# A change to a kernel

A Trainium2 kernel in raw Bass. Each change is traced through the code before it is run; then its result is given, and at the end why.

## The inputs

From the reference program:

~~~python
D_MODEL = 1024
BATCH = 1
SEQ = 1024
DEPTH = 1
D_MIX = D_MODEL
M_HEADS = 4
M_DH = 96
M_W = M_HEADS * M_DH
M_CHUNK = 64
M_CONV = 4
A_HEADS = 6
A_KV = 2
A_DH = 64
A_W = A_HEADS * A_DH
A_KVW = A_KV * A_DH
WINDOW = 128
S_HEADS = 4
S_DH = 64
S_W = S_HEADS * S_DH
S_BLOCK = 128
EPS = 1e-6
SPLITS = (M_W, M_W, M_HEADS, M_HEADS, M_W,
          A_W, A_KVW, A_KVW, A_W,
          S_W, S_W, S_W, S_W)
N_IN = int(sum(SPLITS))
OFFSETS = tuple(int(o) for o in np.cumsum(SPLITS)[:-1])
DEPTH_2 = 2
N_EVEN = (DEPTH_2 + 1) // 2
N_ODD = DEPTH_2 // 2
NSA_HEADS = 8
HEAD_DIM = 64
KV_GROUPS = 2
HEADS_PER_GROUP = NSA_HEADS // KV_GROUPS
N_BRANCH = 3
CMP_BLOCK = 32
CMP_STRIDE = 16
CMP_HIDDEN = 128
SEL_BLOCK = 64
SEL_TOPK = 8
WINDOW_2 = 512
Q_BLOCK = 128
FORCE_BONUS = 1e4
NEG = -1e30
POOL_WIDTH = D_MODEL // 2
POOL_WINDOWS = (2, 4, 8, 16)
POOL_GROUPS = len(POOL_WINDOWS)
POOL_GROUP_DIM = POOL_WIDTH // POOL_GROUPS
NSA_WIDTH = NSA_HEADS * HEAD_DIM
CONV_WIDTH = 31
def setup_inputs(seed=0):
    out = dict(first_inputs(seed))
    for name, value in second_inputs(seed + 1).items():
        if name != "x":
            out[name + "_2"] = value
    return out
def setup_inputs(seed=0):
    import zlib
    import numpy as np
    out = dict(_drawn_inputs(seed))
    spreads = {}
    factors = {'g_post': 2.948,
     'm_conv_b': 6.396,
     'm_b_i': 64.0,
     'm_norm_g': 4.623,
     'm_skip': 7.615,
     'a_sinks': 43.937,
     'cmp_pos_k_2': 29.645,
     'conv_b_pw1_2': 6.078,
     'conv_b_dw_2': 3.332,
     'conv_ln_b_2': 6.388,
     'conv_b_pw2_2': 3.951,
     'cmp_pos_v_2': 3.131}
    for name, (base, spread) in spreads.items():
        noise = np.random.default_rng([zlib.crc32(name.encode()), seed]).standard_normal(out[name].shape)
        drawn = base * np.exp(spread * noise) if base else spread * noise
        out[name] = __import__('jax').numpy.asarray(drawn.astype(out[name].dtype))
    for name, factor in factors.items():
        out[name] = (out[name] * factor).astype(out[name].dtype)
    return out
~~~

## The kernel

This version passes the check below. Parts that the changes do not touch are left out, as marked.

~~~python
import concourse.bass as bass
from concourse import mybir
from contextlib import ExitStack
F32 = mybir.dt.float32
F32R = mybir.dt.float32r
ALU = mybir.AluOpType
ACT = mybir.ActivationFunctionType
AX = mybir.AxisListType
P = 128
S = 1024
D = 1024
KC = D // P
TB = S // P
# ... lines 14 to 16 left out
BIGF = 3e38
M_H, M_D, M_CONV = 4, 96, 4
# ... lines 19 to 27 left out
VGW = M_W + 2 * M_H
N_H, N_G, N_D = 8, 2, 64
N_CMP = 63
FF = 2816
FC = FF // P
CONV_W = 31
GC = 256
G_N = FF // GC
G_T = 3 * G_N
SLOT = KC * VGW
(V_C, V_BMOD, V_GPRE, V_GPOST, V_MIX, V_FFN, V_BPW1, V_BDW, V_LNG, V_LNB, V_BPW2) = (
    0, 8, 32, 40, 48, 64, 80, 96, 104, 112, 120)
V_WDW, V_FINAL = 128, 376
V_CW, V_CB, V_NG, V_SKIP, V_PS = 384, 400, 404, 408, 412
V_POS = 416
N_COLS = 448
class Signals:
    pass
class Unit:
    pass
def build(nc, x, c, w_mod, b_mod, g_pre, g_post, w_in, m_conv_w, m_conv_b, m_wq, m_wk, m_b_i, m_b_f,
          m_norm_g, m_skip, a_sinks, w_out, mix_norm_2, ffn_norm_2, nsa_w_in_2, cmp_pos_k_2,
          cmp_pos_v_2, cmp_k_w1_2, cmp_k_w2_2, cmp_v_w1_2, cmp_v_w2_2, pool_w_2, pool_scale_2,
          mix_w_out_2, conv_w_pw1_2, conv_b_pw1_2, conv_w_dw_2, conv_b_dw_2, conv_ln_g_2,
# ... lines 52 to 81 stand in the diff
        def part(a, shape=None, parts=P):
            n = 1
            for s_ in shape:
                n *= s_
            v = big[0:parts, a:a + n]
            if len(shape) == 2:
                return v.rearrange("p (a b) -> p a b", a=shape[0])
            if len(shape) == 3:
                return v.rearrange("p (a b c) -> p a b c", a=shape[0], b=shape[1])
            return v
        mod_sum = part(KC * D, (3 * D,))
        az = part(0, (3, S))
        sz = part(3072, (2, S))
# ... lines 95 to 100 left out
        first_rows = part(16384, (4, S))
# ... lines 102 to 112 left out
        mrow = part(21908, (3, TB), 4)
        mst = part(21932, (4, TB, M_H))
        second_rows = ht[:, 4:8, :]
# ... lines 116 to 142 stand in the diff
        sg = part(16624, (S,))
# ... lines 144 to 148 left out
        s.small_in = sem("small_in")
# ... lines 150 to 174 left out
        s.g_out = sem("g_out")
# ... lines 176 to 186 left out
        s.e_done = sem("e_done")
# ... lines 188 to 190 left out
        s.exp_done = sem("exp_done")
        s.o_free = sem("o_free")
# ... lines 193 to 214 left out
        s.ht_ready = sem("ht_ready")
# ... lines 216 to 221 stand in the diff
        s.cmp_h2 = sem("cmp_h2")
        s.cmp_copied = sem("cmp_copied")
# ... lines 224 to 232 left out
        g_free = [sem("g_free0"), sem("g_free1")]
# ... lines 234 to 274 left out
        J_OUT = J_IN2 + 4 + 4 + 4
        J_NIN = J_OUT + 8
# ... lines 277 to 280 left out
        def n_slope(h):
            return 2.0 ** (-(h + 1))
        def unit(kind, i, h, q, k, w, v, dist=None, slope=1.0, gate=None, g=0, first=True, last=True):
            un = Unit()
            un.kind, un.i, un.h, un.q, un.k, un.w, un.v = kind, i, h, q, k, w, v
            un.dist, un.slope, un.gate, un.g = dist, slope, gate, g
            un.block = ("swa", "stick").index(kind) * TB + i if kind in ("swa", "stick") else 2 * TB + i
            un.first, un.last = first, last
            return un
        def rows_of(half):
            return slice(64 * half, 64 * half + 64)
        swa_units, stick_units, nsa_units = [], [], []
        for i in range(TB):
            for h in range(A_H):
# ... lines 295 to 297 left out
                swa_units.append(unit(
                    "swa", i, h, aq[rows_of(half), c_, P * i:P * i + P], ak[rows_of(half), P * b0:P * b0 + w], w,
                    lambda b, b0=b0, half=half: av[:, b0 + b, 64 * half:64 * half + 64],
                    swa_bias[:, 256 * h + 256 - w:256 * h + 256], 1.0))
            for h in range(S_H):
                half, c_ = h % 2, h // 2
                w = P * (i + 1)
# ... lines 305 to 331 stand in the diff
        N_PAR = 21
        N_F, N_PW = (0, FC + KC), FC
        N_A = (0, FC)
        N_DOWN = (8, 8 + 8 * G_N)
        LAST = 1 + 3 * (G_N - 1) + 1
        POOL_CONV, PE_CONV = (0, 3), 5
        VECTOR_CONV = [n for n in range(KC) if n not in POOL_CONV and n != PE_CONV]
# ... lines 339 to 347 stand in the diff
            def load(dst, src, arrived):
                sp.dma_start(dst, src).then_inc(arrived, 16)
# ... lines 350 to 352 left out
            def rows(v, n, w=P):
# ... lines 354 to 376 left out
            load(r3[28:32, :], pool_scale_2[0].rearrange("(a b) -> a b", b=P), s.par_in)
            for i, pos in enumerate((cmp_pos_k_2, cmp_pos_v_2)):
                load(r4[16 * i:16 * i + 16, :], pos[0].rearrange("(i two) d -> i (two d)", two=2), s.par_in)
# ... lines 380 to 387 stand in the diff
                for dst, src in pairs:
                    load(dst, src, w_ready[t % 2])
            def joined(t, src, pieces):
                w, at, pairs = tile_of(t, KC, sum(n for _, n in pieces)), 0, []
# ... lines 392 to 482 left out
        def _(pe):
# ... lines 484 to 551 left out
            def attention(units, n0, lag):
                N = len(units)
                for i in range(N + lag + 1):
                    if i < N:
                        un, n = units[i], n0 + i
                        if i >= 2:
                            pe.wait_ge(s.l_done, n - 1)
                        for a in range(0, un.w, 512):
                            e = min(512, un.w - a)
                            last = mm(ps[:, 1024 * (n % 2) + a:1024 * (n % 2) + a + e], un.q, un.k[:, a:a + e],
                                      start=True, stop=True)
                        last.then_inc(s.s_done, 1)
                    if 0 <= i - lag < N:
                        un, n = units[i - lag], n0 + i - lag
                        pe.wait_ge(s.e_done, n + 1)
                        if n >= 1:
                            pe.wait_ge(s.pt_copied, n)
                        row = weights_row(n)
                        for a in range(0, un.w, P):
                            e = min(P, un.w - a)
                            last = pe.transpose(ps[0:e, 2048 + a:2048 + a + P], row[:, a:a + e], ident[:, :])
                        last.then_inc(s.pt_done, 1)
                    if i - lag - 1 >= 0:
                        un, n = units[i - lag - 1], n0 + i - lag - 1
                        pe.wait_ge(s.pt_copied, n + 1)
                        if un.block >= 2 and un.h == 0 and un.first:
                            pe.wait_ge(s.o_free, un.block - 1)
                        half, c_ = un.h % 2, un.h // 2
                        o = bank(6 + un.block % 2)[64 * half:64 * half + 64, P * c_:P * c_ + P]
                        blocks = (un.w + P - 1) // P
                        for b in range(blocks):
                            e = min(P, un.w - P * b)
                            last = mm(o, un.v(b), sc[0:e, 2 + n % 2, P * b:P * b + P],
                                      start=un.first and un.h < 2 and b == 0, stop=un.last and b == blocks - 1,
                                      skip_group_check=True)
                        last.then_inc(s.pv_done, 1)
# ... lines 588 to 692 left out
            def compressed_tokens(kv):
                for g in range(2):
                    pe.wait_ge(s.cmp_hid, 2 * kv + g + 1)
                    if kv:
# ... lines 697 to 705 stand in the diff
                t = T_NIN + at
# ... lines 707 to 712 left out
                else:
                    wide(t, 256, 0, P, 2, norm=2 if at == 0 else None)
                used()
                if at in (2, 5):
# ... lines 717 to 723 stand in the diff
            wp = slot(T_POOL)[:, 0:512].rearrange("p (g e) -> p g e", g=4)
# ... lines 725 to 859 left out
        def _(a):
            f = a.activation
            chained = [0]
            def chain(ins):
                chained[0] += 1
                ins.then_inc(s.act_chain, 1)
                a.wait_ge(s.act_chain, chained[0])
# ... lines 867 to 885 left out
            for k in range(KC):
                a.wait_ge(s.h_mul, k + 1)
                f(ht[:, k, :], ht[:, k, :], ACT.Identity, bias=misc[:, 16 + k:17 + k]).then_inc(s.h_ok, 1)
            def copy_out(j, jobs):
                for outs, m, per, stride, pieces, funcs, scale in jobs:
                    a.wait_ge(s.g_out, j + 1)
                    src = bank(2 * (j % 2), 2)[0:m, :]
                    for i, (o, func) in enumerate(zip(outs, funcs)):
                        piece = src
                        if per:
# ... lines 896 to 902 stand in the diff
                return j
            w8 = A_D ** -0.5
            cp = lambda o, fn=ACT.Copy, sc_=1.0, m=P: ([o], m, 0, 0, None, [fn], sc_)
            jobs = [cp(aq[:, i, :], sc_=w8) for i in range(3)]
# ... lines 907 to 914 left out
            def copy_pt(n, un):
# ... lines 916 to 919 left out
                blocks = (un.w + P - 1) // P
                f(sc[0:e, 2 + n % 2, 0:P * blocks], ps[0:e, 2048:2048 + P * blocks], ACT.Copy).then_inc(s.pt_copied, 1)
            def soft_attention(units, n0):
                N = len(units)
                for i in range(N + LAG):
                    if i < N:
                        un, n = units[i], n0 + i
# ... lines 927 to 934 stand in the diff
            def stick_attention(units, n0):
                N = len(units)
                for i in range(N + LAG_STICK):
                    if i < N:
                        un, n = units[i], n0 + i
                        a.wait_ge(s.s_done, n + 1)
                        if i >= 2:
                            a.wait_ge(s.e_done, n - 1)
# ... lines 943 to 994 left out
            f(mst[:, 3], mst[:, 2], ACT.Sqrt, bias=EPS, scale=1.0 / M_D).then_inc(s.ms_root, 1)
            stage(a, "mlstm_out")
            for k in range(KC):
                j = J_OUT + k
                copy_out(j, [cp(ht[:, k, :])])
                a.wait_ge(g_free[j % 2], j // 2 + 1)
                square(1, k, ht)
            root(1)
            stage(a, "y_1")
# ... lines 1004 to 1016 stand in the diff
                    a.wait_ge(s.cmp_h2, 2)
                for g in range(2):
                    f(hid[:, g, 0:N_CMP], ps[:, 2048 + 512 * g:2048 + 512 * g + N_CMP], ACT.Gelu_apprx_tanh,
                      bias=hbias[:, kv:kv + 1]).then_inc(s.cmp_hid, 1)
            for kv, pairs in enumerate((pairs_k, pairs_v)):
                j = J_NIN + kv
                a.wait_ge(s.g_out, j + 1)
                src = bank(2 * (j % 2), 2)
                for g in range(2):
                    rows = slice(64 * g, 64 * g + 64)
                    f(pairs[0:64, g, :], src[rows, :], ACT.Copy)
                    last = f(pairs[64:128, g, 0:S - 1], src[rows, 1:S], ACT.Copy)
                last.then_inc(g_free[j % 2], 1)
            hidden_values(0)
# ... lines 1031 to 1043 stand in the diff
                f(ht[:, 4 + g, :], ps[:, 2048 + 1024 * (g % 2):3072 + 1024 * (g % 2)], ACT.Copy,
                  scale=cols[:, V_PS + g:V_PS + g + 1]).then_inc(s.pool_copied, 1)
            stage(a, "mixer_turned")
            def product_squares(n, j0):
                for k in range(KC):
                    j = j0 + k
                    a.wait_ge(g_free[j % 2], j // 2 + 1)
# ... lines 1051 to 1111 left out
        def _(v):
# ... lines 1113 to 1115 left out
            def chain(ins):
                chained[0] += 1
                ins.then_inc(s.dve_chain, 1)
                v.wait_ge(s.dve_chain, chained[0])
# ... lines 1120 to 1136 left out
            v.tensor_copy(cols[:, :], ps[:, 0:N_COLS]).then_inc(s.cols_ok, 1)
            def turned(k):
                v.wait_ge(s.tr_done, k + 2)
# ... lines 1140 to 1146 stand in the diff
                w = slot(k)[:, 0:3 * D]
                if k == 0:
                    ts(mod_sum, w, misc[:, 8:9], None, mul).then_inc(s.w_used, 1)
                else:
                    v.wait_ge(s.w_used, k)
                    stt(mod_sum, w, misc[:, 8 + k:9 + k], mod_sum, mul, add).then_inc(s.w_used, 1)
# ... lines 1153 to 1160 left out
            def scaled(src, g0, dst, gains=cols, made=s.h_ok):
                for k in range(KC):
                    stt(dst[:, k, :], src[:, k, :], gains[:, g0 + k:g0 + k + 1], sc[:, 3, :], mul, mul).then_inc(made, 1)
# ... lines 1164 to 1167 left out
            def block_out(un, n):
# ... lines 1169 to 1226 stand in the diff
                    if 0 <= i - 1 < N:
                        divided(n0 + i - 1, units[i - 1])
                    e = i - LAG - 2
                    if e >= 0 and block_end(units, e):
                        block_out(units[e], n0 + e)
# ... lines 1232 to 1342 left out
            def first_added(k):
                chain(stt(ht[:, k, :], ht[:, k, :], misc[:, 48 + k:49 + k], sc[:, 3, :], mul, mul))
                tt(xt[:, k, :], xt[:, k, :], ht[:, k, :], add).then_inc(s.x_add, 1)
            added_and_squared(2, first_added)
            root(2)
            stage(v, "x_1")
# ... lines 1349 to 1368 stand in the diff
                def put(k):
                    j = j0 + k
                    v.wait_ge(s.g_out, j + 1)
                    src = bank(2 * (j % 2), 2)
                    if bias is None:
                        ins = tt(xt[:, k, :], src, xt[:, k, :], add)
                    else:
                        ins = stt(xt[:, k, :], src, cols[:, bias + k:bias + k + 1], xt[:, k, :], add, add)
# ... lines 1377 to 1382 stand in the diff
                t = T_F[l] + q
                v.wait_ge(w_ready[t % 2], i * 48 + arrives[t])
                raw = slot(t)[:, 0:KC * GC]
                v.tensor_copy(w_part[0][:, t % 2, :], raw).then_inc(s.w_hi, 1)
                v.wait_ge(s.w_hi, i * 6 + (G_T * l + q + 1))
                tt(w_part[1][:, t % 2, :], raw, w_part[0][:, t % 2, :].bitcast(F32), sub).then_inc(s.w_split, 1)
# ... lines 1389 to 1481 left out
        def _(g):
            chained = [0]
            def chain(ins):
                chained[0] += 1
                ins.then_inc(s.pool_chain, 1)
                g.wait_ge(s.pool_chain, chained[0])
# ... lines 1488 to 1540 left out
            g.iota(pw_rc, [[1, 16]], base=1, channel_multiplier=0, allow_small_or_imprecise_dtypes=True)\
                .then_inc(s.pw_made, 1)
# ... lines 1543 to 1549 stand in the diff
                w = 2 ** (gi_ + 1)
                src, step = u[:, gi_, :], 1
                for k in range(gi_ + 1):
                    dst = (ta, tb)[k % 2]
# ... lines 1554 to 1560 stand in the diff
                chain(g.tensor_tensor(u[:, gi_, 16:16 + S], src[:, 16:16 + S], u[:, gi_, 16:16 + S], ALU.subtract))
            g.nop().then_inc(s.pool_d, 1)
# ... lines 1563 to 1592 left out
    arrays, args = {}, []
# ... lines 1594 to 1597 left out
    for i, (shape, dtype) in enumerate(_OUTS):
# ... lines 1599 to 1603 left out
~~~

## The check

Each version is built for the chip and then run in the instruction-level simulator with its race detector on. The run must end, and the outputs must be finite and agree with the reference within bounds. A version can fail by a data race, a semaphore race, a deadlock, NaN or inf, wrong values, a read of memory that it has not written, or a refusal by the build. The simulator fills memory that was never written with NaN and refuses most reads of bytes that still belong to an earlier tile. The race detector takes semaphore waits and drains, with what follows from them, as order. Queue order serves between TensorE's matmuls and transposes, except in the row-tile case below; on another engine it does not order a compute instruction's write after an earlier compute instruction's read, whatever the distance. It also counts as data races, when nothing orders them, two engines on one PSUM bank and 32-partition quadrant, reads included; two matmuls from different row tiles of one tiling mode into one bank and quadrant; and two Pool instructions in which different Q7 cores both read or both write the same 16 partitions, the cores being counted from each operand's start partition. A wait on an engine's compute instruction covers its earlier compute instructions. Most reads of SBUF or PSUM bytes last written under another tensor's name are refused, padding included.

## Change 1, to the kernel above

~~~diff
--- before.py
+++ after.py
@@ -52,30 +52,47 @@
           conv_ln_b_2, conv_w_pw2_2, conv_b_pw2_2, ffn_w_gate_2, ffn_w_up_2, ffn_w_down_2,
           final_norm_2, out):
     with ExitStack() as ctx:
-        def sb(name, shape):
-            return ctx.enter_context(nc.sbuf_tensor(name, shape, F32))
+        base = (nc.sbuf_base + 31) // 32 * 32
+        ARENA = 212480
+        ctx.enter_context(nc.sbuf_tensor("arena", [P, ARENA // 4], F32))
+        def place(name, shape, offset, dtype=F32):
+            size = 4
+            for n in shape[1:]:
+                size *= n
+            assert offset + size <= ARENA, name
+            return nc.alloc_sbuf_tensor_at(name, shape, dtype, offset=base + offset)
         def sem(name):
             return ctx.enter_context(nc.semaphore(name))
-        xt = sb("xt", [P, KC, S])
-        ring = sb("ring", [P, 2, SLOT])
-        sc = sb("sc", [P, 4, S])
-        cols = sb("cols", [P, N_COLS])
-        ident = sb("ident", [P, P])
-        ones = sb("ones", [P, P])
-        with ExitStack() as other:
-            ht = other.enter_context(nc.sbuf_tensor("ht", [P, KC, S], F32))
-            big = other.enter_context(nc.sbuf_tensor("big", [P, FC * S], F32))
-            dists = other.enter_context(nc.sbuf_tensor("dists", [P, S + 640], F32))
-            tri = other.enter_context(nc.sbuf_tensor("tri", [P, P], F32))
-        h_part = [ctx.enter_context(nc.sbuf_tensor("h_" + part_, [P, KC, S], F32R)) for part_ in ("high", "low")]
-        w_part = [ctx.enter_context(nc.sbuf_tensor("w_" + part_, [P, 2, KC * GC], F32R)) for part_ in ("high", "low")]
-        act_part = [ctx.enter_context(nc.sbuf_tensor("act_" + part_, [P, 2, 2, S], F32R)) for part_ in ("high", "low")]
+        A_RING = 4 * KC * S
+        A_SC = A_RING + 4 * 2 * SLOT
+        A_SMALL = A_SC + 4 * 4 * S
+        A_MAIN = A_SMALL + 4352
+        A_BIG = A_MAIN + 4 * KC * S
+        A_DISTS = A_BIG + 4 * FC * S
+        xt = place("xt", [P, KC, S], 0)
+        qt = place("qt", [P, N_H, S], 0, F32R)
+        ring = place("ring", [P, 2, SLOT], A_RING)
+        sc = place("sc", [P, 4, S], A_SC)
+        cols = place("cols", [P, N_COLS], A_SMALL)
+        ident = place("ident", [P, P], A_SMALL + 1792)
+        ones = place("ones", [P, P], A_SMALL + 2304)
+        stat = place("stat", [P, 16, 4], A_SMALL + 2816)
+        misc = place("misc", [P, 288], A_SMALL + 3072)
+        ht = place("ht", [P, KC, S], A_MAIN)
+        big = place("big", [P, FC * S], A_BIG)
+        dists = place("dists", [P, S + 640], A_DISTS)
+        tri = place("tri", [P, P], A_DISTS + 4 * (S + 640))
+        kt = place("kt", [P, 8, S], A_BIG, F32R)
+        kc = place("kc", [P, 4, 64], A_BIG + 4 * 22240, F32R)
+        h_part = [place("h_" + part_, [P, KC, S], A_MAIN + 32768 * p_, F32R) for p_, part_ in enumerate(("high", "low"))]
+        w_part = [place("w_" + part_, [P, 2, KC * GC], A_MAIN + 65536 + 16384 * p_, F32R)
+                  for p_, part_ in enumerate(("high", "low"))]
+        act_part = [place("act_" + part_, [P, 2, 2, S], A_MAIN + 98304 + 16384 * p_, F32R)
+                    for p_, part_ in enumerate(("high", "low"))]
         PASSES = ((0, 0), (1, 0), (0, 1))
         swa_bias = dists[:, 0:256 * A_H]
         causal = dists[:, 0:S]
         band = dists[:, S:S + 640]
-        stat = sb("stat", [P, 16, 4])
-        misc = sb("misc", [P, 256])
         ps = ctx.enter_context(nc.psum_tensor("ps", [P, 4096], F32))
         def bank(b, n=1):
             return ps[:, 512 * b:512 * (b + n)]
@@ -116,27 +133,28 @@
         left = sc[:, 0:2, :]
         mkt = ht[0:M_D, 0:4, :]
         mk = ht[:, 4:7, :].rearrange("p a b -> p (a b)").rearrange("p (t h d) -> p t h d", t=TB, h=M_H)
-        nq = part(0, (4, S))
-        ks = part(6144, (S,))
-        kw = part(7168, (S,))
-        vs = part(8192, (TB, P))
-        vw = part(9216, (TB, P))
-        u = part(10240, (4, S + 16))
-        no = part(14400, (4, S))
-        pairs_k = part(14400, (2, S))
-        pairs_v = part(16448, (2, S))
-        tg = part(18496, (2, S))
-        ng = part(20544, (TB, 24))
-        kcmp = part(20736, (N_CMP + 1,))
-        vcmp = part(20800, (N_G, N_D), N_CMP)
-        hid = part(20928, (2, N_CMP + 1))
-        hbias = part(21056, (2,))
-        cdist = part(21060, (TB, N_CMP))
-        force = part(21568, (TB, 16))
-        imp = part(21696, (16 * 6,))
-        psum_p = part(21792, (2, 68))
-        w2s = misc[:, 64:192].rearrange("p (w d) -> p w d", w=2)
-        pw_rc = part(22064, (16,))
+        vs = part(8192, (TB, N_G, N_D + 1))
+        vw = part(9232, (TB, N_G, N_D + 1))
+        u = part(10272, (4, S + 16))
+        no = part(14432, (4, S))
+        pairs_k = part(14432, (2, S))
+        pairs_v = part(16480, (2, S))
+        tg = part(18528, (2, S))
+        ng = part(20576, (TB, 24))
+        vb = part(20768, (N_G, P))
+        hid = part(21024, (2, N_CMP + 1))
+        hbias = part(21152, (2,))
+        cdist = part(21156, (TB, N_CMP))
+        force = part(21664, (TB, 16))
+        imp = part(21792, (16 * 6,))
+        psum_p = part(21888, (2, 68))
+        pw_rc = part(22024, (16,))
+        den = part(22040, (4, 4))
+        flat_ht = ht[:, :, :].rearrange("p a b -> p (a b)")
+        crow = flat_ht[:, 2112:2624].rearrange("p (g n) -> p g n", g=2)
+        oacc = flat_ht[:, 2624:3648].rearrange("p (i n) -> p i n", i=2)
+        pt = sc[:, 2:4, :].rearrange("p a b -> p (a b)")
+        w2k, w2v = misc[:, 64:192], misc[:, 192:256]
         zp = part(0, (KC, S + CONV_W - 1))
         zc = part(8432, (KC, S))
         tap_diag = sc[:, :, :].rearrange("p a b -> p (a b)")[:, 0:CONV_W * P].rearrange("p (t n) -> p t n", t=CONV_W)
@@ -216,6 +234,20 @@
         s.ht_done = sem("ht_done")
         s.ht_copied = sem("ht_copied")
         s.pw_made = sem("pw_made")
+        s.x_spilled = sem("x_spilled")
+        s.x_back = sem("x_back")
+        s.q_high = sem("q_high")
+        s.k_high = sem("k_high")
+        s.n_scored = sem("n_scored")
+        s.n_biased = sem("n_biased")
+        s.n_exp = sem("n_exp")
+        s.c_exp = sem("c_exp")
+        s.c_normed = sem("c_normed")
+        s.n_turned = sem("n_turned")
+        s.n_copied = sem("n_copied")
+        s.n_summed = sem("n_summed")
+        s.o_taken = sem("o_taken")
+        s.o_made = sem("o_made")
         s.cmp_h1 = sem("cmp_h1")
         s.cmp_bias = sem("cmp_bias")
         s.cmp_hid = sem("cmp_hid")
@@ -305,27 +337,41 @@
                 stick_units.append(unit(
                     "stick", i, h, sq[rows_of(half), c_, P * i:P * i + P], sk[rows_of(half), c_, 0:w], w,
                     lambda b, h=h: sv[:, b, 64 * h:64 * h + 64]))
-            for kind in ("cmp", "win", "sel"):
-                for h in range(N_H):
-                    g, c_ = h // 4, h % 4
-                    cols_ = slice(64 * g, 64 * g + 64)
-                    q = nq[rows_of(g), c_, P * i:P * i + P]
-                    branch = ("cmp", "sel", "win").index(kind)
-                    args = dict(slope=n_slope(h), gate=ng[:, i, 3 * h + branch:3 * h + branch + 1], g=g,
-                                first=kind == "cmp", last=kind == "sel")
-                    if kind == "cmp":
-                        un = unit(kind, i, h, q, kcmp[rows_of(g), 0:N_CMP], N_CMP,
-                                  lambda b, g=g: vcmp[:, g, :], cdist[:, i, :], **args)
-                    elif kind == "win":
-                        b0 = max(0, i - 4)
-                        w = P * (i + 1 - b0)
-                        un = unit(kind, i, h, q, kw[rows_of(g), P * b0:P * b0 + w], w,
-                                  lambda b, b0=b0, cols_=cols_: vw[:, b0 + b, cols_], band[:, 640 - w:640], **args)
-                    else:
-                        w = P * (i + 1)
-                        un = unit(kind, i, h, q, ks[rows_of(g), 0:w], w,
-                                  lambda b, cols_=cols_: vs[:, b, cols_], tg[:, g, 0:w], **args)
-                    nsa_units.append(un)
+        def nsa_table():
+            units, banks, pieces, turns, rows = [], [0] * 4, 0, 0, 0
+            for i in range(TB):
+                for br, kind in enumerate(("cmp", "win", "sel")):
+                    for h in range(0, N_H, 4 if kind == "cmp" else 1):
+                        un = Unit()
+                        un.kind, un.br, un.i, un.h, un.g, un.n = kind, br, i, h, h // 4, len(units)
+                        un.b0 = max(0, i - 4) if kind == "win" else 0
+                        un.blocks = 2 if kind == "cmp" else i + 1 - un.b0
+                        un.w = 256 if kind == "cmp" else P * un.blocks
+                        wide = 2 if i >= 4 else 1
+                        bank_ = (un.n * wide) % 4
+                        un.at = 512 * bank_
+                        un.bank_free = max(banks[bank_:bank_ + wide])
+                        banks[bank_:bank_ + wide] = [un.n + 1] * wide
+                        un.first, un.last = un.h % 4 == 0, kind == "cmp" or un.h % 4 == 3
+                        un.pieces = [(a, min(4, un.blocks - a)) for a in range(0, un.blocks, 4)]
+                        un.piece = pieces
+                        pieces += len(un.pieces)
+                        un.row = rows
+                        rows += kind != "cmp"
+                        units.append(un)
+            last_of = [max(un.n for un in units if un.i == i) for i in range(TB)]
+            turn_of = []
+            for step in range(len(units) + 8):
+                if 0 <= step - 2 < len(units):
+                    units[step - 2].turn = turns
+                    turns += len(units[step - 2].pieces)
+                if step - 6 in last_of:
+                    turn_of.append(turns)
+                    turns += 1
+            soft = [un for un in units if un.kind != "cmp"]
+            return units, soft, last_of, turn_of
+        nsa_units, nsa_soft, nsa_last, nsa_turn = nsa_table()
+        N_NSA = len(nsa_units)
         N_SWA = len(swa_units)
         N_FIRST = N_SWA + len(stick_units)
         LAG, LAG_STICK = 2, 3
@@ -339,9 +385,10 @@
         H_MUL = {0: 0, 3: 8, 5: 16, 6: 24}
         H_OK = {0: 0, 2: 8, 3: 16, 4: 24, 5: 32, 6: 40, 7: 48}
         def weights_row(n):
-            return (first_rows if n < N_FIRST else second_rows)[:, n % 4, :]
+            return first_rows[:, n % 4, :]
         def block_end(units, i):
             return i == len(units) - 1 or units[i + 1].i != units[i].i
+        x_kept = nc.dram_tensor("x_kept", [P, KC, S], F32)[:, :, :]
         block = ctx.enter_context(nc.Block())
         @block.sync
         def _(sp):
@@ -380,8 +427,9 @@
             load(misc[0:4, 0:1], m_b_i[0].rearrange("(h o) -> h o", o=1), s.small_in)
             load(misc[0:4, 1:2], m_b_f[0].rearrange("(h o) -> h o", o=1), s.small_in)
             load(misc[:, 2:8], a_sinks[0:1, :].to_broadcast([P, A_H]), s.small_in)
-            load(w2s[:, 0, :], cmp_k_w2_2[0], s.small_in)
-            load(w2s[:, 1, :], cmp_v_w2_2[0], s.small_in)
+            load(w2k[:, 0:64], cmp_k_w2_2[0], s.small_in)
+            load(w2k[:, 64:128], cmp_k_w2_2[0], s.small_in)
+            load(w2v, cmp_v_w2_2[0], s.small_in)
             def tile(t, *pairs):
                 if t >= 2:
                     sp.wait_ge(*freed(t))
@@ -697,9 +745,9 @@
                         pe.wait_ge(s.cmp_copied, g + 1)
                     o = (3584, 3136)[g]
                     if kv == 0:
-                        last = mm(ps[0:64, o:o + N_CMP], w2s[:, 0, :], hid[:, g, 0:N_CMP], start=True, stop=True)
+                        last = mm(ps[:, o:o + N_CMP], w2k, hid[:, g, 0:N_CMP], start=True, stop=True)
                     else:
-                        last = mm(ps[0:N_CMP, o:o + 64], hid[:, g, 0:N_CMP], w2s[:, 1, :], start=True, stop=True)
+                        last = mm(ps[0:N_CMP, o:o + 64], hid[:, g, 0:N_CMP], w2v, start=True, stop=True)
                     last.then_inc(s.cmp_h2, 1)
             sums_made = 0
             for at, kind in enumerate(NIN_TILES):
@@ -717,7 +765,71 @@
                     compressed_tokens(at // 5)
             assert j[0] == J_MIX
             stage(pe, "mixer_in")
-            attention(nsa_units, N_FIRST, LAG)
+            def n_scores(un):
+                if un.bank_free:
+                    pe.wait_ge(s.n_biased, un.bank_free)
+                for r in range(4 if un.kind == "cmp" else 1):
+                    q = qt[:, un.h + r, P * un.i:P * un.i + P]
+                    if un.kind == "cmp":
+                        for part_ in range(2):
+                            last = mm(ps[:, un.at + 64 * r:un.at + 64 * r + 64], q, kc[:, 2 * part_ + un.g, :],
+                                      start=part_ == 0, stop=part_ == 1)
+                    else:
+                        for a in range(0, un.w, 512):
+                            e, k0 = min(512, un.w - a), P * un.b0 + a
+                            for part_ in range(2):
+                                last = mm(ps[:, un.at + a:un.at + a + e], q,
+                                          kt[:, 4 * (un.br - 1) + 2 * part_ + un.g, k0:k0 + e],
+                                          start=part_ == 0, stop=part_ == 1)
+                last.then_inc(s.n_scored, 1)
+            def n_turns(un):
+                if un.kind == "cmp":
+                    pe.wait_ge(s.c_normed, 2 * un.i + un.g + 1)
+                    row = crow[:, un.g, :]
+                else:
+                    pe.wait_ge(s.n_exp, un.row + 1)
+                    row = ht[:, 4 + un.row % 4, :]
+                for m, (a, blocks) in enumerate(un.pieces):
+                    t = un.turn + m
+                    if t >= 2:
+                        pe.wait_ge(s.n_copied, t - 1)
+                    for b in range(blocks):
+                        last = pe.transpose(ps[:, 2048 + 512 * (t % 2) + P * b:2048 + 512 * (t % 2) + P * b + P],
+                                            row[:, P * (a + b):P * (a + b) + P], ident[:, :])
+                    last.then_inc(s.n_turned, 1)
+            def n_values(un):
+                o = bank(6 + un.g)
+                if un.first and un.i + un.br:
+                    pe.wait_ge(s.o_taken, 2 * (3 * un.i + un.br - 1) + un.g + 1)
+                for m, (a, blocks) in enumerate(un.pieces):
+                    pe.wait_ge(s.n_copied, un.turn + m + 1)
+                    for b in range(blocks):
+                        weights = pt[:, 512 * ((un.piece + m) % 4) + P * b:512 * ((un.piece + m) % 4) + P * b + P]
+                        if un.kind == "cmp":
+                            last = mm(o[:, P * b:P * b + P], weights, vb[:, un.g, :], start=b == 0, stop=True,
+                                      skip_group_check=True)
+                        else:
+                            r, at = un.h % 4, a + b
+                            last = mm(o[:, 65 * r:65 * r + 65], weights, (vw, vs)[un.br - 1][:, un.b0 + at, un.g, :],
+                                      start=r == 0 and at == 0, stop=at == un.blocks - 1, skip_group_check=True)
+                    last.then_inc(s.n_summed, 1)
+            def n_heads(i):
+                t = nsa_turn[i]
+                pe.wait_ge(s.o_made, i + 1)
+                pe.wait_ge(s.n_copied, t - 1)
+                for c_ in range(4):
+                    last = pe.transpose(ps[:, 2048 + 512 * (t % 2) + P * c_:2048 + 512 * (t % 2) + P * c_ + P],
+                                        oacc[:, i % 2, P * c_:P * c_ + P], ident[:, :])
+                last.then_inc(s.n_turned, 1)
+            for step in range(N_NSA + 6):
+                if step < N_NSA:
+                    n_scores(nsa_units[step])
+                if 0 <= step - 2 < N_NSA:
+                    n_turns(nsa_units[step - 2])
+                if 0 <= step - 3 < N_NSA:
+                    n_values(nsa_units[step - 3])
+                if step - 6 in nsa_last:
+                    n_heads(nsa_last.index(step - 6))
             stage(pe, "mixer_attended")
             need(T_POOL)
             pe.wait_ge(s.pool_d, 1)
@@ -896,7 +1008,7 @@
                             piece = src[:, 0:per * stride].rearrange("p (b n) -> p b n", b=per)
                             piece = piece[:, :, pieces[i][0]:pieces[i][1]]
                         if len(o.shape) == 4:
-                            piece = piece.rearrange("p b (h d) -> p b h d", h=M_H)
+                            piece = piece.rearrange("p b (h d) -> p b h d", h=o.shape[2])
                         last = f(o, piece, func, scale=scale)
                     last.then_inc(g_free[j % 2], 1)
                     j += 1
@@ -927,8 +1039,7 @@
                         a.wait_ge(s.l_done, n + 1)
                         r = stat[:, n % 16, :]
                         row = weights_row(n)[:, 0:un.w]
-                        if un.kind == "swa":
-                            f(r[:, 3:4], misc[:, 2 + un.h:3 + un.h], ACT.Exp, bias=r[:, 0:1])
+                        f(r[:, 3:4], misc[:, 2 + un.h:3 + un.h], ACT.Exp, bias=r[:, 0:1])
                         f(row, row, ACT.Exp, bias=r[:, 0:1], scale=-1.0, accum_out=r[:, 1:2]).then_inc(s.exp_done, 1)
                     if i >= LAG:
                         copy_pt(n0 + i - LAG, units[i - LAG])
@@ -1004,13 +1115,23 @@
             for k in range(KC):
                 a.wait_ge(s.x_add, k + 1)
                 square(2, k, xt)
+            a.dma_start(x_kept, xt[:, :, :]).then_inc(s.x_spilled, 16)
             root(2)
             stage(a, "x_1")
             def queries(j, i):
                 a.wait_ge(s.g_out, j + 1)
+                if i == 0:
+                    a.wait_ge(s.x_spilled, 16)
                 src = bank(2 * (j % 2), 2)
-                f(nq[0:64, i, :], src[0:64, :], ACT.Copy, scale=N_D ** -0.5 / n_slope(i))
-                f(nq[64:128, i, :], src[64:128, :], ACT.Copy, scale=N_D ** -0.5 / n_slope(i + 4)).then_inc(g_free[j % 2], 1)
+                f(qt[0:64, i, :], src[0:64, :], ACT.Copy, scale=N_D ** -0.5 / n_slope(i)).then_inc(s.q_high, 1)
+                f(qt[64:128, 4 + i, :], src[64:128, :], ACT.Copy, scale=N_D ** -0.5 / n_slope(i + 4)).then_inc(s.q_high, 1)
+            def keys(j, br):
+                a.wait_ge(s.g_out, j + 1)
+                src = bank(2 * (j % 2), 2)
+                for g in range(2):
+                    for half in range(2):
+                        last = f(kt[64 * half:64 * half + 64, 4 * br + g, :], src[64 * g:64 * g + 64, :], ACT.Copy)
+                last.then_inc(s.k_high, 1)
             def hidden_values(kv):
                 a.wait_ge(s.cmp_bias, kv + 1)
                 if kv:
@@ -1031,13 +1152,46 @@
             for i in range(4):
                 queries(J_NIN + 2 + i, i)
             hidden_values(1)
-            j = copy_out(J_NIN + 6, [cp(ks), cp(kw)])
-            jobs = [([vs[:, 2 * i:2 * i + 2, :], vw[:, 2 * i:2 * i + 2, :], ng[:, 2 * i:2 * i + 2, :]], P, 2, 512,
+            keys(J_NIN + 6, 1)
+            keys(J_NIN + 7, 0)
+            j = J_NIN + 8
+            jobs = [([vs[:, 2 * i:2 * i + 2, :, 0:N_D], vw[:, 2 * i:2 * i + 2, :, 0:N_D], ng[:, 2 * i:2 * i + 2, :]], P, 2, 512,
                      [(0, 128), (128, 256), (256, 280)], [ACT.Copy, ACT.Copy, ACT.Sigmoid], 1.0) for i in range(4)]
             jobs += [cp(u[:, i, 16:S + 16]) for i in range(4)]
             assert copy_out(j, jobs) == J_MIX
             stage(a, "mixer_in")
-            soft_attention(nsa_units, N_FIRST)
+            def n_exps(un):
+                a.wait_ge(s.n_biased, un.n + 1)
+                r = stat[:, un.n % 16, :]
+                if un.kind == "cmp":
+                    for m in range(4):
+                        row = crow[:, un.g, 64 * m:64 * m + N_CMP]
+                        last = f(row, row, ACT.Exp, bias=r[:, m:m + 1], scale=-1.0)
+                    last.then_inc(s.c_exp, 1)
+                else:
+                    row = ht[:, 4 + un.row % 4, 0:un.w]
+                    f(row, row, ACT.Exp, bias=r[:, 0:1], scale=-1.0).then_inc(s.n_exp, 1)
+            def n_copies(un):
+                for m, (_, blocks) in enumerate(un.pieces):
+                    t, p_ = un.turn + m, un.piece + m
+                    a.wait_ge(s.n_turned, t + 1)
+                    if p_ >= 4:
+                        a.wait_ge(s.n_summed, p_ - 3)
+                    f(pt[:, 512 * (p_ % 4):512 * (p_ % 4) + P * blocks],
+                      ps[:, 2048 + 512 * (t % 2):2048 + 512 * (t % 2) + P * blocks], ACT.Copy).then_inc(s.n_copied, 1)
+            for step in range(N_NSA + 6):
+                if step < N_NSA:
+                    n_exps(nsa_units[step])
+                if step == N_NSA:
+                    a.dma_start(xt[:, :, :], x_kept).then_inc(s.x_back, 16)
+                if 0 <= step - 2 < N_NSA:
+                    n_copies(nsa_units[step - 2])
+                if step - 6 in nsa_last:
+                    i = nsa_last.index(step - 6)
+                    t = nsa_turn[i]
+                    a.wait_ge(s.n_turned, t + 1)
+                    f(no[:, :, P * i:P * i + P],
+                      bank(4 + t % 2).rearrange("p (c t) -> p c t", c=4), ACT.Copy).then_inc(s.n_copied, 1)
             stage(a, "mixer_attended")
             for g in range(4):
                 a.wait_ge(s.pool_mm, g + 1)
@@ -1140,7 +1294,7 @@
                 v.tensor_copy(xt[:, k, :], bank(2 + 2 * (k % 2), 2)).then_inc(s.tr_free, 1)
             added_and_squared(0, turned)
             v.wait_ge(s.cols_ok, 1)
-            v.wait_ge(s.small_in, 80)
+            v.wait_ge(s.small_in, 96)
             v.wait_ge(s.c_act, 1)
             for k in range(KC):
                 v.wait_ge(w_ready[k % 2], arrives[k])
@@ -1169,58 +1323,40 @@
                 src = bank(6 + un.block % 2)
                 t = slice(P * un.i, P * un.i + P)
                 v.wait_ge(s.pv_done, n + 1)
-                if un.kind == "sel":
-                    ins = v.tensor_copy(no[:, :, t], src.rearrange("p (c t) -> p c t", c=4))
-                else:
-                    z = (az if un.kind == "swa" else sz)[:, :, t]
-                    ins = tt(z, src[:, 0:P * z.shape[1]].rearrange("p (c t) -> p c t", t=P), z, mul)
-                ins.then_inc(s.o_free, 1)
+                z = (az if un.kind == "swa" else sz)[:, :, t]
+                tt(z, src[:, 0:P * z.shape[1]].rearrange("p (c t) -> p c t", t=P), z, mul).then_inc(s.o_free, 1)
             def divided(n, un):
                 r = stat[:, n % 16, :]
                 row = weights_row(n)[:, 0:un.w]
-                v.wait_ge(s.exp_done, n - (N_FIRST - N_SWA if n >= N_FIRST else 0) + 1)
-                if un.kind == "swa":
-                    chain(tt(r[:, 1:2], r[:, 1:2], r[:, 3:4], add))
-                if un.kind == "cmp" and un.i == 0:
-                    chain(ts(r[:, 1:2], r[:, 1:2], 1e-30, None, mx))
+                v.wait_ge(s.exp_done, n + 1)
+                chain(tt(r[:, 1:2], r[:, 1:2], r[:, 3:4], add))
                 chain(v.reciprocal(r[:, 2:3], r[:, 1:2]))
-                if un.kind == "cmp":
-                    prob = psum_p[:, un.g, 4:4 + N_CMP]
-                    if un.h % 4 == 0:
-                        chain(ts(prob, row, r[:, 2:3], None, mul))
-                    else:
-                        chain(stt(prob, row, r[:, 2:3], prob, mul, add))
-                if un.gate is not None:
-                    ts(row, row, r[:, 2:3], un.gate, mul, mul).then_inc(s.e_done, 1)
-                else:
-                    ts(row, row, r[:, 2:3], None, mul).then_inc(s.e_done, 1)
-            def selection(un):
-                pp = psum_p[:, un.g, :]
+                ts(row, row, r[:, 2:3], None, mul).then_inc(s.e_done, 1)
+            def selection(i, g):
+                w = P * (i + 1)
+                pp = psum_p[:, g, :]
                 i0, i1, top, rep = (imp[:, 16 * a_:16 * a_ + 16] for a_ in range(4))
                 chain(v.tensor_reduce(i0, pp[:, 4:68].rearrange("p (j n) -> p j n", n=4)[:, :, 0:3], AX.X, add))
                 chain(tt(i1, pp[:, 7:68:4], pp[:, 3:64:4], add))
                 chain(stt(i0, i1, 0.5, i0, mul, add))
-                chain(tt(i0, i0, force[:, un.i, :], add))
+                chain(tt(i0, i0, force[:, i, :], add))
                 chain(v.max(top[:, 0:8], i0))
                 chain(v.match_replace(rep, top[:, 0:8], i0, -BIGF))
                 chain(ts(rep, rep, -2e38, NEG, ALU.is_gt, mul))
-                nb = 2 * (un.i + 1)
-                chain(tt(tg[:, un.g, 0:un.w].rearrange("p (b n) -> p b n", b=nb),
-                         causal[:, P * (7 - un.i):P * (7 - un.i) + un.w].rearrange("p (b n) -> p b n", b=nb),
+                nb = 2 * (i + 1)
+                chain(tt(tg[:, g, 0:w].rearrange("p (b n) -> p b n", b=nb),
+                         causal[:, P * (7 - i):P * (7 - i) + w].rearrange("p (b n) -> p b n", b=nb),
                          rep[:, 0:nb].unsqueeze(2).to_broadcast([P, nb, 64]), add))
             def soft_attention(units, n0):
                 N = len(units)
                 for i in range(N + LAG + 2):
                     if i < N:
                         un, n = units[i], n0 + i
-                        if un.kind == "sel" and un.h % 4 == 0:
-                            selection(un)
                         v.wait_ge(s.s_done, n + 1)
                         if i >= 4:
                             v.wait_ge(s.pt_done, n - 3)
                         r = stat[:, n % 16, :]
-                        first = misc[:, 56 + un.h:57 + un.h] if un.kind == "swa" else (
-                            1e20 if un.kind == "cmp" else BIGF)
+                        first = misc[:, 56 + un.h:57 + un.h]
                         v.tensor_tensor_reduce(weights_row(n)[:, 0:un.w], un.dist,
                                                ps[:, 1024 * (n % 2):1024 * (n % 2) + un.w],
                                                -un.slope, first, add, ALU.min, r[:, 0:1]).then_inc(s.l_done, 1)
@@ -1349,20 +1485,110 @@
             scaled(xt, V_MIX, ht)
             v.wait_ge(s.pw_made, 1)
             v.reciprocal(pw_rc, pw_rc)
-            for kv in range(2):
+            def queries_low(j, i):
+                src = bank(2 * (j % 2), 2)
+                v.wait_ge(s.q_high, 2 * i + 1)
+                stt(qt[64:128, i, :], src[0:64, :], N_D ** -0.5 / n_slope(i), qt[0:64, i, :].bitcast(F32), mul, sub)
+                v.wait_ge(s.q_high, 2 * i + 2)
+                stt(qt[0:64, 4 + i, :], src[64:128, :], N_D ** -0.5 / n_slope(i + 4), qt[64:128, 4 + i, :].bitcast(F32),
+                    mul, sub).then_inc(g_free[j % 2], 1)
+            def keys_low(j, br, count):
+                src = bank(2 * (j % 2), 2)
+                v.wait_ge(s.k_high, count)
+                for g in range(2):
+                    rows = slice(64 * g, 64 * g + 64)
+                    for half in range(2):
+                        ins = tt(kt[64 * half:64 * half + 64, 4 * br + 2 + g, :], src[rows, :],
+                                 kt[rows, 4 * br + g, :].bitcast(F32), sub)
+                ins.then_inc(g_free[j % 2], 1)
+            def compressed_bias(kv):
                 v.wait_ge(s.cmp_h1, kv + 1)
                 v.tensor_copy(hbias[:, kv:kv + 1], ps[:, 3072:3073]).then_inc(s.cmp_bias, 1)
-                for g in range(2):
-                    v.wait_ge(s.cmp_h2, 2 * kv + g + 1)
-                    src = ps[:, (3584, 3136)[g]:(3648, 3200)[g]]
-                    if kv == 0:
-                        ins = v.tensor_copy(kcmp[64 * g:64 * g + 64, 0:N_CMP], src[0:64, 0:N_CMP])
-                    else:
-                        ins = v.tensor_copy(vcmp[:, g, :], src[0:N_CMP, :])
-                    ins.then_inc(s.cmp_copied, 1)
+            compressed_bias(0)
+            queries_low(J_NIN + 2, 0)
+            queries_low(J_NIN + 3, 1)
+            for g in range(2):
+                v.wait_ge(s.cmp_h2, g + 1)
+                src = ps[:, (3584, 3136)[g]:(3584, 3136)[g] + N_CMP]
+                chain(v.tensor_copy(kc[:, g, 0:N_CMP], src))
+                tt(kc[:, 2 + g, 0:N_CMP], src, kc[:, g, 0:N_CMP].bitcast(F32), sub).then_inc(s.cmp_copied, 1)
+            queries_low(J_NIN + 4, 2)
+            queries_low(J_NIN + 5, 3)
+            compressed_bias(1)
+            keys_low(J_NIN + 6, 1, 1)
+            keys_low(J_NIN + 7, 0, 2)
+            for g in range(2):
+                v.wait_ge(s.cmp_h2, 3 + g)
+                src = ps[:, (3584, 3136)[g]:(3648, 3200)[g]]
+                v.tensor_copy(vb[0:N_CMP, g, 0:64], src[0:N_CMP, :])
+                v.tensor_copy(vb[64:64 + N_CMP, g, 64:128], src[0:N_CMP, :]).then_inc(s.cmp_copied, 1)
             v.memset(psum_p, 0.0)
+            v.memset(vs[:, :, :, N_D:N_D + 1], 1.0)
+            v.memset(vw[:, :, :, N_D:N_D + 1], 1.0)
             stage(v, "mixer_in")
-            soft_attention(nsa_units, N_FIRST)
+            chain(v.memset(crow, 0.0))
+            def n_biases(un):
+                v.wait_ge(s.n_scored, un.n + 1)
+                r = stat[:, un.n % 16, :]
+                if un.kind == "cmp":
+                    if un.i:
+                        v.wait_ge(s.n_turned, nsa_units[un.n - 18].turn + 1)
+                    for m in range(4):
+                        ins = v.tensor_tensor_reduce(
+                            crow[:, un.g, 64 * m:64 * m + N_CMP], cdist[:, un.i, :],
+                            ps[:, un.at + 64 * m:un.at + 64 * m + N_CMP], -n_slope(un.h + m), 1e20, add, ALU.min,
+                            r[:, m:m + 1])
+                else:
+                    if un.row >= 4:
+                        before = nsa_soft[un.row - 4]
+                        v.wait_ge(s.n_turned, before.turn + len(before.pieces))
+                    dist = band[:, 640 - un.w:640] if un.kind == "win" else tg[:, un.g, 0:un.w]
+                    ins = v.tensor_tensor_reduce(ht[:, 4 + un.row % 4, 0:un.w], dist, ps[:, un.at:un.at + un.w],
+                                                 -n_slope(un.h), BIGF, add, ALU.min, r[:, 0:1])
+                ins.then_inc(s.n_biased, 1)
+            def c_normed(un):
+                n = 2 * un.i + un.g
+                row = crow[:, un.g, :].rearrange("p (r n) -> p r n", r=4)[:, :, 0:N_CMP]
+                d = den[:, un.g, :]
+                v.wait_ge(s.c_exp, n + 1)
+                chain(v.tensor_reduce(d, row, AX.X, add))
+                if un.i == 0:
+                    chain(ts(d, d, 1e-30, None, mx))
+                chain(v.reciprocal(d, d))
+                tt(row, row, d.unsqueeze(2).to_broadcast([P, 4, N_CMP]), mul).then_inc(s.c_normed, 1)
+                v.wait_ge(s.c_normed, n + 1)
+                chain(v.tensor_reduce(psum_p[:, un.g, 4:4 + N_CMP], row.rearrange("p r n -> p n r"), AX.X, add))
+            def n_outs(un):
+                v.wait_ge(s.n_summed, un.piece + len(un.pieces))
+                o = oacc[:, un.i % 2, 256 * un.g:256 * un.g + 256].rearrange("p (r d) -> p r d", r=4)
+                gate = ng[:, un.i, 12 * un.g + (0, 2, 1)[un.br]:12 * un.g + 12:3]
+                src = bank(6 + un.g)
+                if un.kind == "cmp":
+                    if un.i >= 2:
+                        v.wait_ge(s.n_turned, nsa_turn[un.i - 2] + 1)
+                    tt(o, src[:, 0:256].rearrange("p (r d) -> p r d", r=4), gate.unsqueeze(2).to_broadcast([P, 4, N_D]),
+                       mul).then_inc(s.o_taken, 1)
+                else:
+                    d = den[:, 2 + un.g, :]
+                    src = src[:, 0:260].rearrange("p (r n) -> p r n", r=4)
+                    chain(v.reciprocal(d, src[:, :, N_D]))
+                    chain(tt(d, d, gate, mul))
+                    for m in range(4):
+                        ins = stt(o[:, m, :], src[:, m, 0:N_D], d[:, m:m + 1], o[:, m, :], mul, add)
+                    ins.then_inc(s.o_taken, 1)
+                    if un.kind == "sel" and un.g == 1:
+                        v.wait_ge(s.o_taken, 6 * un.i + 6)
+                        v.nop().then_inc(s.o_made, 1)
+            for step in range(N_NSA + 5):
+                if step < N_NSA:
+                    un = nsa_units[step]
+                    n_biases(un)
+                    if un.kind == "win" and un.h in (1, 3):
+                        selection(un.i, un.h // 2)
+                if 0 <= step - 1 < N_NSA and nsa_units[step - 1].kind == "cmp":
+                    c_normed(nsa_units[step - 1])
+                if 0 <= step - 4 < N_NSA and nsa_units[step - 4].last:
+                    n_outs(nsa_units[step - 4])
             stage(v, "mixer_attended")
             stage(v, "mixer_turned")
             def add_product(j0, bias, norm):
@@ -1377,6 +1603,7 @@
                     ins.then_inc(g_free[j % 2], 1)
                 added_and_squared(norm, put)
                 root(norm)
+            v.wait_ge(s.x_back, 16)
             add_product(J_MIX, None, 3)
             stage(v, "x_2")
             def split_tile(l, i, q):
@@ -1543,7 +1770,7 @@
             chain(g.memset(u[:, :, 0:16], 0.0))
             stage(g, "mixer_in")
             ta = ht[:, 0:2, :].rearrange("p a b -> p (a b)")
-            tb = ht[:, 2:4, :].rearrange("p a b -> p (a b)")
+            tb = flat_ht[:, 1056:2096]
             chain(g.memset(ta[:, 0:16], 0.0))
             chain(g.memset(tb[:, 0:16], 0.0))
             for gi_ in range(4):
@@ -1554,7 +1781,7 @@
                     chain(g.tensor_tensor(dst[:, 16:16 + S], src[:, 16:16 + S], src[:, 16 - step:16 - step + S], ALU.add))
                     src, step = dst, 2 * step
                 rcw = pw_rc[:, 0:w]
-                tw = misc[:, 192:192 + w]
+                tw = misc[:, 256:256 + w]
                 chain(g.tensor_scalar(tw, rcw, float(w), 1.0, ALU.mult, ALU.max))
                 chain(g.tensor_tensor(src[:, 16:16 + w], src[:, 16:16 + w], tw, ALU.mult))
                 chain(g.tensor_scalar(src[:, 16:16 + S], src[:, 16:16 + S], 1.0 / w, 1.0, ALU.mult, ALU.mult))
~~~

### Trace

1. Inventory in diff order.
- Allocation: one "arena" of 212480 bytes per partition, with tensors at fixed offsets. New names are qt (over xt), kt and kc (over big). misc grows to 288.
- Parts: vs and vw gain a 65th column, vb replaces vcmp, kc replaces kcmp. den, crow, oacc and pt are new, and pw_rc moves to 22024.
- Semaphores: x_spilled through o_made are added.
- Schedule: `nsa_table` gives banks 0 to 3, pieces and turns. weights_row loses second_rows. x_kept is a DRAM tensor.
- Loads: a doubled w2k and w2v, and small_in goes from 80 to 96.
- PE: the second-layer product for kv == 0 now writes 128 partitions; n_scores, n_turns, n_values and n_heads are new.
- ACT: the spill, queries, keys, n_exps, n_copies and the xt reload.
- DVE: low parts, kc, vb, memsets, n_biases, c_normed, n_outs, and the x_back wait.
- Pool: tb moves to flat_ht[1056:2096], tw to misc[256:].

2. Space. SLOT = 8*392 = 3136, so the ring takes 25088 bytes and A_SC = 57856. A_SMALL = 74240, A_MAIN = 78592, A_BIG = 111360, A_DISTS = 201472. tri ends at 201472 + 6656 + 512 = 208640. act_part ends at 78592 + 131072 = 209664, below 212480. misc ends at 3072 + 1152 = 4224, below 4352. The arena is 212480 bytes, and 208 KiB is 212992. Rounding the base up costs at most 31 bytes, and every `assert offset + size <= ARENA` holds.

3. small_in. The visible loads are m_b_i, m_b_f, a_sinks, k_w2 twice and v_w2: six at 16 each, 96. `v.wait_ge(s.small_in, 96)` matches.

4. Can ACT overwrite xt through qt while xt is still needed? ACT waits for each x_add, then issues `a.dma_start(x_kept, xt...)` with +16. queries(i=0) waits `s.x_spilled, 16`. The DVE reads in `scaled(xt, V_MIX, ht)` raise h_ok, which precedes the products behind g_out. The reload is issued at step N_NSA, after ACT has waited for n_biased of the last unit, and those biases follow every score that reads qt. DVE then waits `s.x_back, 16`. The reuse is ordered.

5. Do ACT and DVE collide on a PSUM quadrant in queries? After q_high 2i+1, DVE reads src[0:64] while ACT may still read src[64:128]. These are quadrants 0-1 against 2-3, and a collision needs one bank and one quadrant. The second stt waits for 2i+2. Each stt has one PSUM input and one SBUF input, which is legal.

6. kt coverage. `keys(J_NIN + 6, 1)` fills high planes 4 and 5 on both halves, and keys_low fills 6 and 7. `keys(..., 0)` fills 0 and 1, and then 2 and 3. PE reads 4*(br-1) + 2*part + g, which gives 0 to 3 for win and 4 to 7 for sel. All 1024 columns are written. qt planes are likewise filled on both halves for all 8 heads.

7. kc coverage. The tensor is `place("kc", [P, 4, 64], A_BIG + 4 * 22240, F32R)`. Its only writes are `v.tensor_copy(kc[:, g, 0:N_CMP], src)` and `tt(kc[:, 2 + g, 0:N_CMP], ...)`. With N_CMP = 63 these cover columns 0 to 62 of planes 0 to 3. The read is in n_scores for kind "cmp": `mm(ps[:, un.at + 64 * r:...+ 64], q, kc[:, 2 * part_ + un.g, :], ...)`, with 64 columns. Who writes column 63? The name kc first appears in this diff and the omitted lines are unchanged, so none of them can write under kc. No memset of kc is in any hunk. For unit 0 (i=0, h=0, g=0, at=0), the first matmul reads plane 0, elements 0 to 63 of each partition. Element 63 is big element 22303. It was either never written or last written under "big", and both reads are refused. That n_biases later reads only 63 score columns does not help, because the operand read itself is the fault.

8. vb coverage, as a second place of the same kind. The writes are `vb[0:N_CMP, g, 0:64]` and `vb[64:64 + N_CMP, g, 64:128]`. n_values passes `vb[:, un.g, :]`, all 128 partitions by 128 columns. Rows 63 and 127 and the two off-diagonal blocks have no writer in the diff, which memsets psum_p, crow and the ones columns of vs and vw, but not vb. The product needs zeros there: output columns 0:64 also sum rows 64 to 126 of the second head's weights. Old contents of big would give wrong sums. crow's zero at column 63 does not cancel NaN and does not touch the off-diagonal blocks. This comes three steps after unit 0's scores.

9. The moved pw_rc. Elements 22024 to 22039 now lie inside mst (21932 to 22059), where the old 22064 lay past it. The Pool iota's preceding waits are in left-out lines, so whether it is ordered after mLSTM cannot be settled. It remains a possible race.

10. Unit schedule. For i=0 the units are cmp 0 and 4, win 0 to 7, sel 0 to 7: 18 units, one bank each, so unit 4 reuses bank 0 with bank_free = 1. `nsa_units[un.n - 18]` is therefore the same group one i earlier. For i=4 each unit takes two banks, with the larger of the two counts. Turns alternate banks 4 and 5, and t waits n_copied t-1. At step 17+6 PE makes the head turn after n_turns and n_values. ACT copies in the same order, and o_made comes from step 17+4. No cycle appears.

11. Other new accesses. selection for g=0 runs after win h=1, when c_normed of unit 0 is done (step 1), and for g=1 after win h=3. tg is complete before sel at unit 10. Pool's ta reaches 1040 and tb spans 1056 to 2096, with crow from 2112, so they are disjoint. oacc ends at 3648, below row 4 at 4096.

12. Weighing. The read of kc column 63 is certain on every schedule and is the first PE operand of the new attention. vb's unwritten blocks follow shortly. The pw_rc overlap is only possible and rests on unseen waits. The forecast is a refusal for reading memory that was not written under that tensor, with NaN or wrong values only if that check were to miss it.

Verdict before the run: it reads memory that it has not written, or goes out of bounds (chance of passing: 6 in 100).

### Result

The version read memory that it had not written, or went out of bounds.

~~~text
RuntimeError: Attempt to read data for sbuf tensor kc_63 (id: 21) accessed memory that's potentially conflicting with
  - big_59 (line 63, 
~~~

## Trying a fix

Step 7 of the trace found this fault: kc_63 in the message is the tensor kc, and big_59 is big beneath it; the rest is cut. Column 63 needs a writer ordered before unit 0's scores. The zeros that step 8 misses in vb are the same slip, so one memset can supply both.

~~~diff
--- before.py
+++ after.py
@@ -1506,4 +1506,6 @@
                 v.tensor_copy(hbias[:, kv:kv + 1], ps[:, 3072:3073]).then_inc(s.cmp_bias, 1)
             compressed_bias(0)
+            chain(v.memset(vb, 0.0))
+            v.tensor_copy(kc[:, :, N_CMP:N_CMP + 1], vb[:, 0, 0:4].unsqueeze(2))
             queries_low(J_NIN + 2, 0)
             queries_low(J_NIN + 3, 1)
~~~

The copy gives column 63 of all four kc planes a zero under kc's own name, before the cmp_copied increments that PE waits for. The chained memset clears all of vb before its two diagonal blocks are filled. No semaphore count used elsewhere and no byte of space changes. The remaining risk is a fault hidden so far, chiefly pw_rc inside mst against the Pool iota, or an unseen user of vb's bytes; success is likelier than not. Chance of passing: 72 in 100.

The patched version passed the check.

By the printed lines, both operands now have a writer for all they read, and the run reported no fault; it was not run on a chip. One run tested both lines together, so neither is proven alone. The `vb` memset cures a fault in sums that are used. The `kc` copy supplies a padding column that no used result needs. No part of the change is given up; DVE waits once more, for the memset. `pw_rc` still lies inside `mst`, and no race was reported.

## Why change 1 failed

A matmul operand is read whole, so each of its elements needs a write under its own name. The kernel before the change kept to this: `kcmp` was read as `0:N_CMP`, and `vcmp` had only N_CMP partitions.

For `kc` the missing column matters to the checker only: an output column depends on its own moving column, and `n_biases` reads 63. By the code, it would not harm a chip. The unwritten blocks of `vb` enter sums that are used.

The trace in hindsight. The forecast was right, and step 7 decided it. It left open whether those bytes had been written before; the message points to `big`. Step 8 named a second fault, unwritten blocks of `vb`; the patched version zeroes them, though no run shows what `vb` alone would do. Step 9 rested on left-out lines: `pw_rc` at 22024 to 22039 does lie inside `mst`, 21932 to 22059. The patched version keeps that layout and its run reported no race.

To carry over. When a new tensor is placed over older storage, compare the full extent each instruction reads, matmul operands above all, with the extent written under that name, including a padding column whose result nobody uses. For block-diagonal operands, also find who writes the zero blocks.
